# A change to a kernel

A Trainium2 kernel in raw Bass. Each change is traced through the code before it is run; then its result is given, and at the end why.

## The inputs

From the reference program:

~~~python
D_MODEL = 2048
BATCH = 1
SEQ = 256
DEPTH = 2
D_MIX = D_MODEL
D_POOL = D_MIX // 2
POOL_WINDOWS = (2, 4, 8, 16)
N_POOL_GROUPS = len(POOL_WINDOWS)
POOL_C = D_POOL // N_POOL_GROUPS
N_HEADS = 8
NOPE_DIM = 128
ROPE_DIM = 64
V_DIM = 128
D_ATT = N_HEADS * V_DIM
Q_LORA = D_MODEL // 4
KV_LORA = D_MODEL // 4
ROPE_THETA = 10000.0
Q_BLOCK = 128
D_IN = D_POOL + Q_LORA + KV_LORA + ROPE_DIM
D_FF = 5632
CONV_W = 3
PLE_DIM = 256
EPS = 1e-6
kernel_name = 'hybrid_pool_mla_convffn_ple'
_drawn_inputs = setup_inputs
def setup_inputs(seed: int = 0) -> dict:
    key = jax.random.key(seed)
    ks = jax.random.split(key, 24)
    f32 = jnp.float32
    def nrm(k, shape, fan_in):
        return jax.random.normal(k, shape, f32) * (fan_in ** -0.5)
    def gain(k, shape):
        return 1.0 + 0.02 * jax.random.normal(k, shape, f32)
    return {
        'x': jax.random.normal(ks[0], (BATCH, SEQ, D_MODEL), f32),
        'p': jax.random.normal(ks[1], (DEPTH, BATCH, SEQ, PLE_DIM), f32),
        'positions': jnp.broadcast_to(jnp.arange(SEQ, dtype=jnp.int32), (BATCH, SEQ)),
        'norm_mix_g': gain(ks[2], (DEPTH, D_MODEL)),
        'w_in': nrm(ks[3], (DEPTH, D_MODEL, D_IN), D_MODEL),
        'pool_w': nrm(ks[4], (DEPTH, N_POOL_GROUPS, POOL_C, POOL_C), POOL_C),
        'pool_scale': gain(ks[5], (DEPTH, D_POOL)),
        'q_norm_g': gain(ks[6], (DEPTH, Q_LORA)),
        'w_uq': nrm(ks[7], (DEPTH, Q_LORA, N_HEADS * (NOPE_DIM + ROPE_DIM)), Q_LORA),
        'kv_norm_g': gain(ks[8], (DEPTH, KV_LORA)),
        'w_ukv': nrm(ks[9], (DEPTH, KV_LORA, N_HEADS * (NOPE_DIM + V_DIM)), KV_LORA),
        'w_out': nrm(ks[10], (DEPTH, D_MIX, D_MODEL), D_MIX),
        'norm_ffn_g': gain(ks[11], (DEPTH, D_MODEL)),
        'w_up': nrm(ks[12], (DEPTH, D_MODEL, 2 * D_FF), D_MODEL),
        'conv_w': nrm(ks[13], (DEPTH, CONV_W, D_FF), CONV_W),
        'conv_b': 0.01 * jax.random.normal(ks[14], (DEPTH, D_FF), f32),
        'w_down': nrm(ks[15], (DEPTH, D_FF, D_MODEL), D_FF),
        'norm_ple_g': gain(ks[16], (DEPTH, D_MODEL)),
        'w_ple': nrm(ks[17], (DEPTH, PLE_DIM, D_MODEL), PLE_DIM),
        'w_ple_gate': nrm(ks[18], (DEPTH, D_MODEL, D_MODEL), D_MODEL),
        'final_norm_g': gain(ks[19], (D_MODEL,)),
    }
def setup_inputs(seed=0):
    import zlib
    import numpy as np
    out = dict(_drawn_inputs(seed))
    spreads = {}
    factors = {'norm_mix_g': 3.844,
     'pool_scale': 3.944,
     'q_norm_g': 8.0,
     'kv_norm_g': 8.0,
     'norm_ffn_g': 3.499,
     'conv_b': 8.0,
     'norm_ple_g': 8.0,
     'final_norm_g': 2.917}
    for name, (base, spread) in spreads.items():
        noise = np.random.default_rng([zlib.crc32(name.encode()), seed]).standard_normal(out[name].shape)
        drawn = base * np.exp(spread * noise) if base else spread * noise
        out[name] = __import__('jax').numpy.asarray(drawn.astype(out[name].dtype))
    for name, factor in factors.items():
        out[name] = (out[name] * factor).astype(out[name].dtype)
    return out
~~~

## The kernel

This version passes the check below. Parts that the changes do not touch are left out, as marked.

~~~python
from contextlib import ExitStack
import numpy as np
import concourse.bass as bass
from concourse import mybir
P = 128
F32 = mybir.dt.float32
F32R = mybir.dt.float32r
I32 = mybir.dt.int32
ACT = mybir.ActivationFunctionType
ALU = mybir.AluOpType
POOL_WINDOWS = (2, 4, 8, 16)
HEADS, NOPE, ROPE, VDIM = 8, 128, 64, 128
# ... lines 13 to 15 left out
CHUNK = 2048
HALF = CHUNK // 2
RAW_SLOTS = 4
HALF_SLOTS = 6
AHEAD = 4
# ... lines 21 to 26 stand in the diff
    units = d_ff // BLK
# ... lines 28 to 35 stand in the diff
    b, block = 0, {}
    for name, n in (("cq", 1), ("ckv", 1), ("kr", 1), ("pool", 2), ("qrope", 1), ("qnope", 2), ("knope", 2),
                    ("v", 2), ("poolw", 2), ("out", n_blk), ("ffn", units * (2 + n_blk)), ("ple", 2 * n_blk)):
        block[name] = b
        b += n
    j, job = 0, {}
    for name, n in (("mix", kt // 2), ("cq", 2), ("kr", 1), ("ckv", 2), ("diff", 4), ("qrope", 2),
                    ("heads", 3 * HEADS), ("ffn_norm", kt // 2), ("ffn", 4 * units), ("p", 1), ("ple_norm", kt // 2)):
# ... lines 44 to 59 stand in the diff
            last[block[name] + i] = 2 * chunk[name] + m
    for i in range(n_blk):
        last[block["ple"] - n_blk + i] = 2 * (chunk["ple"] - n_blk + i) + 1
    return dict(last=last, n_blk=n_blk, units=units, kt=kt, chunk=chunk, chunks=c, block=block, blocks=b, job=job, jobs=j)
def head_jobs(first):
    s, t, y, n = {}, {}, {}, first
    for i in range(HEADS + 2):
# ... lines 67 to 76 left out
def build(nc, x, p, positions, norm_mix_g, w_in, pool_w, pool_scale, q_norm_g, w_uq, kv_norm_g, w_ukv,
          w_out, norm_ffn_g, w_up, conv_w, conv_b, w_down, norm_ple_g, w_ple, w_ple_gate, final_norm_g, out):
    L, D, _ = w_in.shape
    S = x.shape[1]
    D_FF = w_down.shape[1]
    D_POOL = pool_scale.shape[1]
    LORA = w_uq.shape[1]
    PLE = w_ple.shape[1]
    TT = S // P
    plan = layer_plan(D, D_FF)
    N_BLK, UNITS, KT = plan["n_blk"], plan["units"], plan["kt"]
    CH, BL, JB = plan["chunk"], plan["block"], plan["job"]
    CHUNKS, BLOCKS, JOBS = plan["chunks"], plan["blocks"], plan["jobs"]
    LKT = LORA // P
    PKT = D_POOL // P
# ... lines 92 to 97 stand in the diff
    JS, JT, JY = head_jobs(JB["heads"])
    LAST = plan["last"]
    G_MIX, G_FFN, G_PLE = 0, KT, 2 * KT
    POOL_S = 3 * KT
# ... lines 102 to 108 left out
    with ExitStack() as ctx:
        def sb(name, shape, dt=F32, scope=ctx):
            return scope.enter_context(nc.sbuf_tensor(name, shape, dt))
        def sem(name):
            return ctx.enter_context(nc.semaphore(name))
        raw = sb("raw", [P, RAW_SLOTS, CHUNK])
        w_hi = sb("w_hi", [P, HALF_SLOTS, HALF], F32R)
        w_lo = sb("w_lo", [P, HALF_SLOTS, HALF], F32R)
        xa = (sb("xa_hi", [P, KT, S], F32R), sb("xa_lo", [P, KT, S], F32R))
# ... lines 118 to 130 left out
        rstd = {n: sb(f"rstd_{n}", [P, TT]) for n in ("mix", "q", "kv", "ffn", "ple", "final")}
# ... lines 132 to 152 left out
        with ExitStack() as scope:
            with ExitStack() as early:
                lat = sb("lat", [P, 2, TT, BLK], scope=early)
                kr_tok = sb("kr_tok", [P, TT, P], scope=early)
                kr_in = sb("kr_in", [P, TT, ROPE], scope=early)
# ... lines 158 to 185 left out
        acc = [ctx.enter_context(nc.psum_tensor(f"acc{i}", [P, 2, BLK], F32)) for i in range(2)]
        tps = ctx.enter_context(nc.psum_tensor("tps", [P, T_BANKS, BLK], F32))
        raw_landed = [sem(f"raw_landed{i}") for i in range(RAW_SLOTS)]
        slot_seen = sem("slot_seen")
        scores_seen = sem("scores_seen")
        hi_done = sem("hi_done")
        lo_done = sem("lo_done")
        w_used = sem("w_used")
        pair_ready = sem("pair_ready")
        acc_free = [sem(f"acc_free{i}") for i in range(2)]
# ... lines 196 to 213 left out
        sq_lat_done = sem("sq_lat_done")
        rstd_step = sem("rstd_step")
        rstd_done = sem("rstd_done")
# ... lines 217 to 222 stand in the diff
        diff_hi = sem("diff_hi")
        qr_step = sem("qr_step")
        qr_hi = sem("qr_hi")
# ... lines 226 to 244 left out
        LAT_Q, LAT_KV = 0, LKT
        DIFF = 2 * LKT
        Q_T, K_T = 0, HEADS
# ... lines 248 to 253 stand in the diff
        def scalar_of(col):
            return prm[:, col:col + 1]
        def load_x(eng, j):
            cols = slice(j * BLK, (j + 1) * BLK)
            eng.dma_start(h[:, :, cols], x.rearrange("o (t p) n -> p (o t) n", p=P)[:, :, cols]).then_inc(
                x_landed[j], 16)
        block = ctx.enter_context(nc.Block())
        @block.sync
        def _(sp):
            def load(l, c, pieces):
                slot = c % RAW_SLOTS
                sp.wait_ge(lo_done, 2 * CHUNKS * l + 2 * c + 2)
                sp.sem_inc(slot_seen, 1)
                src, width, shape = pieces
                dst = raw[:, slot, 0:width]
                if shape is not None:
                    dst = dst.rearrange("p (a b) -> p a b", b=shape)
                sp.dma_start(dst, src).then_inc(raw_landed[slot], 16)
            def rows(w, l, k0, nk, cols, n):
                view = w.rearrange("l (k p) n -> l p k n", p=P)
                return view[bass.ds(l, 1), :, bass.ds(k0, nk), bass.ds(cols, n)].rearrange("l p k n -> p (l k) n")
            def square(w, l, k4, col):
                return rows(w, l, 4 * k4, 4, col, BLK), CHUNK, BLK
# ... lines 277 to 280 left out
            for i, g in enumerate((norm_mix_g, norm_ffn_g, norm_ple_g)):
                sp.dma_start(rows_g[KT * i:KT * (i + 1)], g.rearrange("l (k p) -> k l p", p=P)).then_inc(
# ... lines 283 to 286 left out
                conv_landed, 16)
            sp.dma_start(rows_c[1][0:FKT], conv_w[:, 2].rearrange("l (k p) -> k l p", p=P)).then_inc(conv_landed, 16)
            sp.dma_start(rows_c[1][FKT:2 * FKT], conv_b.rearrange("l (k p) -> k l p", p=P)).then_inc(
# ... lines 290 to 301 stand in the diff
                        c += 1
                load(l, c, (heads_cols(w_uq, l, NOPE + ROPE, 0, LKT, NOPE, ROPE), CHUNK, ROPE))
                for i in range(2):
                    load(l, c + 1 + i, (heads_cols(w_uq, l, NOPE + ROPE, 2 * i, 2, 0, NOPE), CHUNK, NOPE))
                c += 3
                for c0 in (0, NOPE):
# ... lines 308 to 317 stand in the diff
                    c += 1
                def gate_up(l, u, c):
                    for col in (0, D_FF):
                        for k in range(KT // 4):
                            load(l, c, (rows(w_up, l, 4 * k, 4, col + u * BLK, BLK), CHUNK, BLK))
                            c += 1
                    return c
                def load_at(l, c, before, pieces):
                    slot = c % RAW_SLOTS
                    sp.wait_ge(lo_done, 2 * CHUNKS * l + 2 * before + 2 * c + 2)
                    sp.sem_inc(slot_seen, 1)
                    src, width, shape = pieces
                    sp.dma_start(raw[:, slot, 0:width].rearrange("p (a b) -> p a b", b=shape),
                                 src).then_inc(raw_landed[slot], 16)
# ... lines 332 to 354 left out
            for c in range(AHEAD // 2):
                sp.wait_ge(lo_done, 2 * CHUNKS * L + 2 * c + 2)
                sp.sem_inc(raw_landed[c % RAW_SLOTS], 16)
# ... lines 358 to 363 left out
        def _(pool):
# ... lines 365 to 427 left out
            def factor(done, src, dst, n_terms, step0, halved=False):
                k = 0
                pool.wait_ge(rstd_done, done + 1)
                if src.shape[-1] == N_BLK and len(src.shape) == 3:
                    pool.tensor_tensor(part[:, :, :], src[:, :, 0:2], src[:, :, 2:4], ALU.add).then_inc(rstd_step, 1)
# ... lines 433 to 435 left out
                    k, src = 2, mean[:, :]
                pool.tensor_tensor(mean[:, :], src, consts[:, n_terms, :], ALU.mult).then_inc(rstd_step, 1)
# ... lines 438 to 449 left out
            with pool.Fori(0, L) as l:
# ... lines 451 to 458 left out
                pool.wait_ge(t_ready, JOBS * l + JB["ffn"] + 1)
                pool.dma_start(p_tok[:, :, :], p_v[bass.ds(l, 1)].rearrange("l p t n -> p (l t) n")).then_inc(
                    p_landed, 16)
                pool.wait_ge(g_hi, UNITS * l + UNITS)
                pool.tensor_tensor(xa[1][:, 0:4, :], conv[:, :, :], xa[0][:, 0:4, :].bitcast(F32),
                                   ALU.subtract).then_inc(g_lo, 1)
# ... lines 465 to 485 left out
            pool.tensor_tensor(rstd["final"][:, :], part[:, :, 0], consts[:, C_POWER, :], ALU.pow).then_inc(
                rstd_done, 1)
        @block.scalar
        def _(act):
            copy = nc.scalar.activation
            with nc.allow_non_contiguous_dma(reason="256 positions, once"):
                act.dma_start(pos_i[:, :], positions.rearrange("o (t p) -> p (o t)", p=P)).then_inc(pos_landed, 16)
            load_x(act, 0)
            load_x(act, 1)
            def split(l, m):
# ... lines 496 to 503 stand in the diff
            act.sem_inc(sq_done, TT)
            act.wait_ge(dve_setup, DVE_REDUCED)
            copy(sin[:, :, :], red[:, 0], ACT.Sin).then_inc(act_setup, 1)
            copy(cos[:, :, :], red[:, 1], ACT.Sin).then_inc(act_setup, 1)
            copy(table_word[:, :], inv_freq[:, 0:1], ACT.Tanh)
            def gained(l, job, dst, kt, gain, done):
                act.wait_ge(t_ready, JOBS * l + job + 1)
                for i in range(2):
                    ins = copy(dst[0][:, kt + i, :], tps[:, job % T_BANKS, i * S:(i + 1) * S], ACT.Copy,
                               scale=scalar_of(gain + i))
# ... lines 514 to 529 left out
            def whole(l, b, bank, dst, done):
                copy(dst, acc[b % 2][:, bank, :], ACT.Copy).then_inc(done, 1)
            with act.Fori(0, L) as l:
# ... lines 533 to 538 left out
                steps(l, 2, 4)
                for i in range(6, 8):
# ... lines 541 to 553 stand in the diff
                            act.wait_ge(sq_lat_done, 2 * TT * l + t + 1)
                        copy(sq_lat[:, t, :], lat[:, i, t, :], ACT.Square,
                             accum_out=sumsq_lat[:, i, t:t + 1]).then_inc(sq_lat_done, 1)
                latent(0)
# ... lines 558 to 580 stand in the diff
                    for t in range(TT):
                        copy(up_[0][:, t, :], acc[b % 2][:, t, :], ACT.Copy,
                             scale=rstd["mix"][:, t:t + 1]).then_inc(upool_hi, 1)
                def diffs(i):
                    for k in range(2):
                        job = JB["diff"] + 2 * i + k
                        act.wait_ge(t_ready, JOBS * l + job + 1)
                        kt = DIFF + 4 * i + 2 * k
# ... lines 589 to 599 stand in the diff
                    else:
                        act.wait_ge(pair_ready, 5 * l + number)
                    for k in range(2):
# ... lines 603 to 620 stand in the diff
                        act.wait_ge(pair_ready, 5 * l + 3)
                    else:
# ... lines 623 to 629 stand in the diff
                    for k in range(4):
                        kt = 4 * n + k
                        copy(xb[0][:, kt, :], acc[b % 2][:, k // 2, (k % 2) * S:(k % 2 + 1) * S], ACT.Copy,
                             scale=scalar_of(POOL_S + kt)).then_inc(ypool_hi, 1)
                for i in range(HEADS + 2):
# ... lines 635 to 638 left out
                    if i >= 2:
                        act.wait_ge(t_ready, JOBS * l + JY[i - 2] + 1)
                        copy(xb[0][:, PKT + i - 2, :], tps[:, JY[i - 2] % T_BANKS, 0:S], ACT.Copy).then_inc(y_hi, 1)
                    if 1 <= i <= HEADS:
                        act.wait_ge(t_ready, JOBS * l + JT[i - 1] + 1)
                        copy(pt[0][:, :], tps[:, JT[i - 1] % T_BANKS, 0:3 * P], ACT.Copy).then_inc(pt_hi, 1)
                    if i < HEADS:
                        act.wait_ge(s_ready, HEADS * l + i + 1)
                        copy(prob[:, i % 2, 0:P], prob[:, i % 2, 0:P], ACT.Exp, bias=nmx[:, i % 2, 0:1],
# ... lines 648 to 656 stand in the diff
                        steps(l, 49 + i, 50 + i)
                def norm_job(job0, i, dst, gain):
                    gained(l, job0 + i, dst, 2 * i, gain + 2 * i, hT_hi)
                def out_job(j):
                    for i in (2 * j, 2 * j + 1):
                        norm_job(JB["ffn_norm"], i, xa, G_FFN)
# ... lines 663 to 674 left out
                def split_u(l, v, m):
                    c = m // 2
                    act.wait_ge(raw_landed[c % RAW_SLOTS],
                                l * (CHUNKS // RAW_SLOTS * 16) + v * (UNIT_CHUNKS // RAW_SLOTS * 16)
                                + (c // RAW_SLOTS * 16 + 16))
                    act.wait_ge(w_used, l * (2 * CHUNKS) + v * UNIT_HALVES + (m + 1))
                    copy(w_hi[:, half_of(m), :], raw[:, c % RAW_SLOTS, (m % 2) * HALF:(m % 2 + 1) * HALF],
                         ACT.Copy).then_inc(hi_done, 1)
                def unit(l, u, v, with_down):
# ... lines 684 to 690 left out
                    def rows_out(k, dst):
                        at_block(k)
                        for t in range(TT):
                            copy(dst[:, t, :], acc[(b0 + k) % 2][:, t, :], ACT.Copy,
                                 scale=rstd["ffn"][:, t:t + 1]).then_inc(acc_free[(b0 + k) % 2], 1)
                    if with_down:
# ... lines 697 to 699 left out
                        copy(gt[0][:, :, :], conv[:, :, :], ACT.Copy).then_inc(g_hi, 1)
# ... lines 701 to 706 left out
                    copy(sig[:, :, :], conv[:, :, :], ACT.Tanh, scale=0.5).then_inc(tanh_done, 1)
# ... lines 708 to 715 left out
                copy(xa[0][:, 0:4, :], conv[:, :, :], ACT.Copy).then_inc(g_hi, 1)
# ... lines 717 to 722 left out
                copy(ppt[0][:, :, :].rearrange("p a b -> p (a b)"), tps[:, JB["p"] % T_BANKS, :], ACT.Copy).then_inc(
# ... lines 724 to 726 left out
                def pw_out(i):
                    for k in range(2):
# ... lines 729 to 733 left out
                        for t in range(TT):
                            copy(pw[:, i, t, k * BLK:(k + 1) * BLK], acc[b % 2][:, t, :], ACT.Copy).then_inc(
                                acc_free[b % 2], 1)
                def gate_tanh(j):
# ... lines 738 to 743 left out
                    for t in range(TT):
                        copy(sg[:, j % 2, t, :], acc[b % 2][:, t, :], ACT.Tanh,
                             scale=rstd["ple"][:, t:t + 1]).then_inc(acc_free[b % 2], 1)
# ... lines 747 to 773 left out
        def _(dve):
# ... lines 775 to 781 left out
            dve.sem_inc(lo_done, 2 * RAW_SLOTS)
            dve.sem_inc(acc_free[0], 2)
# ... lines 784 to 792 left out
            dve.wait_ge(pool_setup, 10 + ROPE // 2)
# ... lines 794 to 819 left out
            dve.tensor_copy(prm[:, 0:ROWS_G], acc[1][:, 0, 0:ROWS_G]).then_inc(prm_ready, 1)
            dve.wait_ge(prm_ready, 1)
            def split(l, m, v=None):
                c = m // 2
                if v is None:
                    base = l * (2 * CHUNKS)
                else:
# ... lines 827 to 834 stand in the diff
            def lo(dst, src, hi, gain=None):
                if gain is None:
                    return dve.tensor_tensor(dst, src, hi.bitcast(F32), ALU.subtract)
                return dve.scalar_tensor_tensor(dst, src, gain, hi.bitcast(F32), ALU.mult, ALU.subtract)
            def gained(l, job, dst, kt, gain, hi_sem, value):
# ... lines 840 to 856 left out
            dve.sem_inc(acc_free[1], 2)
# ... lines 858 to 861 left out
            with dve.Fori(0, L) as l:
# ... lines 863 to 870 left out
                def latent(i):
                    dve.wait_ge(rstd_done, 5 * l + 3 + i)
                    for t in range(TT):
                        ins = dve.tensor_scalar(lat[:, i, t, :], lat[:, i, t, :],
                                                rstd[("q", "kv")[i]][:, t:t + 1], None, ALU.mult)
                    ins.then_inc(lat_norm, 1)
                latent(0)
# ... lines 878 to 886 stand in the diff
                dve.tensor_tensor(o1, x1, cos[:, :, :], ALU.mult)
                dve.tensor_tensor(kr_tmp[:, 0], x2, sin[:, :, :], ALU.mult)
                dve.tensor_tensor(o2, x2, cos[:, :, :], ALU.mult)
                dve.tensor_tensor(kr_tmp[:, 1], x1, sin[:, :, :], ALU.mult).then_inc(kr_step, 1)
                dve.wait_ge(kr_step, 3 * l + 1)
                dve.tensor_tensor(o1, o1, kr_tmp[:, 0], ALU.subtract)
# ... lines 893 to 906 stand in the diff
                        dve.wait_ge(upool_hi, 2 * TT * l + TT * i + t + 1)
                        lo(up_[1][:, t, :], acc[b % 2][:, t, :], up_[0][:, t, :],
                           rstd["mix"][:, t:t + 1]).then_inc(acc_free[b % 2], 1)
                def diffs(i):
                    for k in range(2):
                        job = JB["diff"] + 2 * i + k
                        dve.wait_ge(diff_hi, 4 * l + 2 * i + k + 1)
                        kt = DIFF + 4 * i + 2 * k
# ... lines 915 to 925 stand in the diff
                    q = acc[b % 2][:, t, :].rearrange("p (h c) -> p h c", c=ROPE)
                    o = qr_tok[:, t, :].rearrange("p (h c) -> p h c", c=ROPE)
                    tmp = [qr_tmp[:, i, :].rearrange("p (h c) -> p h c", c=half) for i in range(2)]
                    ct, st = (z[:, t, :].unsqueeze(1).broadcast_to([P, HEADS, half]) for z in (cos, sin))
                    q1, q2 = q[:, :, 0:half], q[:, :, half:ROPE]
                    o1, o2 = o[:, :, 0:half], o[:, :, half:ROPE]
# ... lines 932 to 934 left out
                    dve.tensor_tensor(tmp[1], q1, st, ALU.mult).then_inc(acc_free[b % 2], 1)
                    dve.wait_ge(qr_step, 3 * TT * l + 3 * t + 1)
                    dve.tensor_tensor(o1, o1, tmp[0], ALU.subtract).then_inc(qr_step, 1)
# ... lines 938 to 944 stand in the diff
                        two = lambda x: x[:, kt + 2 * k:kt + 2 * k + 2, :].rearrange("p a b -> p (a b)")
# ... lines 946 to 970 stand in the diff
                        kt = 4 * n + i
                        if i % 2 == 0:
                            dve.wait_ge(ypool_hi, PKT * l + kt + 2)
                        ins = lo(xb[1][:, kt, :], acc[b % 2][:, i // 2, (i % 2) * S:(i % 2 + 1) * S],
                                 xb[0][:, kt, :], scalar_of(POOL_S + kt))
                        if i % 2:
                            ins.then_inc(acc_free[b % 2], 1)
                for i in range(HEADS + 2):
# ... lines 979 to 993 left out
                    if i >= 2:
                        dve.wait_ge(y_hi, HEADS * l + i - 1)
                        lo(xb[1][:, PKT + i - 2, :], tps[:, JY[i - 2] % T_BANKS, 0:S],
                           xb[0][:, PKT + i - 2, :]).then_inc(t_done, 1)
                    if 1 <= i <= HEADS:
                        dve.wait_ge(pt_hi, HEADS * l + i)
                        lo(pt[1][:, :], tps[:, JT[i - 1] % T_BANKS, 0:3 * P], pt[0][:, :]).then_inc(t_done, 1)
                    if i < HEADS:
                        dve.wait_ge(e_done, HEADS * l + i + 1)
                        dve.reciprocal(prec[:, k, :], psums[:, k, :]).then_inc(p_rec, 1)
                        dve.wait_ge(p_rec, HEADS * l + i + 1)
# ... lines 1005 to 1013 stand in the diff
                        steps(l, 49 + i, 50 + i)
                def add_block(l, b, j, v, finished):
                    block_ready(dve, l, b, v)
                    for t in range(TT):
                        hb = h[:, t, j * BLK:(j + 1) * BLK]
                        dve.tensor_tensor(hb, acc[b % 2][:, t, :], hb, ALU.add).then_inc(acc_free[b % 2], 1)
                    if finished:
                        dve.wait_ge(acc_free[b % 2], BLOCKS * l + 2 * (b // 2 + 2))
# ... lines 1022 to 1041 left out
                def unit(l, u, vv, with_down):
# ... lines 1043 to 1055 left out
                    if with_down:
                        go(0, 2)
                        dve.wait_ge(g_hi, UNITS * l + u)
                        lo(gt[1][:, :, :], conv[:, :, :], gt[0][:, :, :]).then_inc(g_lo, 1)
# ... lines 1060 to 1116 left out
                lo(two(ppt[1]), tps[:, JB["p"] % T_BANKS, :], two(ppt[0])).then_inc(t_done, 1)
# ... lines 1118 to 1123 left out
                def gate(j):
                    b = BL["ple"] + 2 + j + 2 * (j // 2)
                    dve.wait_ge(acc_free[b % 2], BLOCKS * l + 2 * (b // 2 + 2))
                    if j % 2 == 0:
                        bp = BL["ple"] + 4 * (j // 2) + 1
                        dve.wait_ge(acc_free[bp % 2], BLOCKS * l + 2 * (bp // 2 + 2))
# ... lines 1130 to 1146 left out
                dve.tensor_copy(prm, prm_all[:, bass.ds(l + 1, 1), :].rearrange("p a b -> p (a b)")).then_inc(
# ... lines 1148 to 1162 left out
        def _(pe):
            pe.sem_inc(w_used, HALF_SLOTS)
# ... lines 1165 to 1169 left out
            def three(dst, a_hi, a_lo, b_hi, b_lo, first, last):
                pe.matmul(dst, a_hi, b_hi, start=first, stop=False)
                pe.matmul(dst, a_lo, b_hi, start=False, stop=False)
                return pe.matmul(dst, a_hi, b_lo, start=False, stop=last)
            def halves(l, m, v=None):
                base = l * (2 * CHUNKS) + (2 * RAW_SLOTS + m + 1) if v is None else \
                    l * (2 * CHUNKS) + v * UNIT_HALVES + (2 * RAW_SLOTS + m + 1)
                pe.wait_ge(lo_done, base)
                return w_hi[:, half_of(m), :], w_lo[:, half_of(m), :]
            def free_acc(l, b, v=None):
                if v is None:
                    pe.wait_ge(acc_free[b % 2], BLOCKS * l + 2 * (b // 2 + 1))
                else:
                    pe.wait_ge(acc_free[b % 2], BLOCKS * l + (2 + N_BLK) * v + 2 * (b // 2 + 1))
            def square_half(l, m, b, x, kt, first, last, v=None):
                hi, lo = halves(l, m, v)
                if first:
                    free_acc(l, b, v)
                for k in range(2):
                    cols = slice(k * BLK, (k + 1) * BLK)
                    for t in range(TT):
                        tok = slice(t * P, (t + 1) * P)
                        ins = three(acc[b % 2][:, t, :], x[0][:, kt + k, tok], x[1][:, kt + k, tok], hi[:, cols],
                                    lo[:, cols], first and k == 0, last and k == 1)
                ins.then_inc(w_used, 1)
            def square_halves(l, m, b, x, a, z, v=None):
                for i in range(a, z):
                    square_half(l, m + i, b, x, 2 * i, i == 0, i == KT // 2 - 1, v)
# ... lines 1198 to 1202 left out
            def block_split(l, b, v=None):
                if v is None:
                    pe.wait_ge(acc_free[b % 2], BLOCKS * l + 2 * (b // 2 + 2))
                else:
                    pe.wait_ge(acc_free[b % 2], BLOCKS * l + (2 + N_BLK) * v + 2 * (b // 2 + 2))
# ... lines 1208 to 1225 left out
            with pe.Fori(0, L) as l:
                m, b = 0, BL["cq"]
                for i in range(4):
                    jobs_split(l, JB["mix"] + 2 * i + 1)
                    square_halves(l, m, b, xa, 2 * i, 2 * i + 2)
                    if i < 2:
                        pe.wait_ge(x_landed[i + 2], 16)
# ... lines 1233 to 1268 stand in the diff
                    block_split(l, BL["pool"] + i)
                    for k in range(2):
                        g = 2 * i + k
                        job = JB["diff"] + g
                        bank = new_job(l, job)
                        for n in range(2):
                            f = slice((2 * k + n) * P, (2 * k + n + 1) * P)
# ... lines 1276 to 1290 left out
                for i in range(2):
                    hi, lo = halves(l, m + i)
                    for k in range(2):
                        cols = slice(k * BLK, (k + 1) * BLK)
                        for t in range(TT):
                            tok = slice(t * P, (t + 1) * P)
                            kt = 2 * i + k
                            ins = three(acc[b % 2][:, t, :], xb[0][:, LAT_Q + kt, tok], xb[1][:, LAT_Q + kt, tok],
                                        hi[:, cols], lo[:, cols], kt == 0, kt == LKT - 1)
                    ins.then_inc(w_used, 1)
                def by_feature(m, b, lat_t):
                    parts = []
                    for n in range(2):
                        free_acc(l, b + n)
                        for i in range(2):
                            for k in range(LKT):
                                if n == 0 and i == 0:
                                    parts.append(halves(l, m + k))
                                hi, lo = parts[k]
                                for bank in range(2):
                                    dst = acc[(b + n) % 2][:, bank, i * S:(i + 1) * S]
                                    hd = 4 * n + 2 * bank + i
                                    cols = slice(hd * NOPE, (hd + 1) * NOPE)
                                    ins = three(dst, hi[:, cols], lo[:, cols], xb[0][:, lat_t + k, :],
                                                xb[1][:, lat_t + k, :], k == 0, k == LKT - 1)
                                if n == 1 and i == 1:
                                    ins.then_inc(w_used, 1)
# ... lines 1318 to 1330 left out
                for n in range(2):
                    free_acc(l, b + n)
                    for k in range(LKT):
                        if n == 0:
                            parts.append(halves(l, m + k))
                        hi, lo = parts[k]
                        cols = slice(n * BLK, (n + 1) * BLK)
                        for t in range(TT):
                            tok = slice(t * P, (t + 1) * P)
                            ins = three(acc[(b + n) % 2][:, t, :], xb[0][:, LAT_KV + k, tok],
                                        xb[1][:, LAT_KV + k, tok], hi[:, cols], lo[:, cols], k == 0, k == LKT - 1)
                        if n == 1:
                            ins.then_inc(w_used, 1)
                    if n == 0:
                        ins.then_inc(pair_ready, 1)
                def scores(i):
                    bank = new_job(l, JS[i]) if i > 0 else tps[:, JS[0] % T_BANKS]
                    for t in range(TT):
                        tok = slice(t * P, (t + 1) * P)
                        nk = (t + 1) * P
# ... lines 1351 to 1364 left out
                def probs(i):
                    pe.wait_ge(p_norm, HEADS * l + i + 1)
                    bank = new_job(l, JT[i])
                    for n in range(3):
                        ins = pe.transpose(bank[:, n * P:(n + 1) * P], prob[:, i % 2, n * P:(n + 1) * P],
                                           ident[:, :])
# ... lines 1371 to 1389 stand in the diff
                for i in range(HEADS + 2):
                    if i < HEADS:
                        scores(i)
                    if 2 <= i <= HEADS:
                        outputs(i - 2)
                    if 1 <= i <= HEADS:
# ... lines 1396 to 1428 left out
                def down(m, b, g, v=None):
                    for i in range(2):
                        hi, lo = halves(l, m + i, v)
                        if i == 0:
                            free_acc(l, b, v)
                        for k in range(2):
                            cols = slice(k * BLK, (k + 1) * BLK)
                            for t in range(TT):
                                tok = slice(t * P, (t + 1) * P)
# ... lines 1438 to 1440 left out
                        ins.then_inc(w_used, 1)
# ... lines 1442 to 1537 left out
~~~

## The check

Each version is built for the chip and then run in the instruction-level simulator with its race detector on. The run must end, and the outputs must be finite and agree with the reference within bounds. A version can fail by a data race, a semaphore race, a deadlock, NaN or inf, wrong values, a read of memory that it has not written, or a refusal by the build. The simulator fills memory that was never written with NaN and refuses most reads of bytes that still belong to an earlier tile.

## Change 1, to the kernel above

~~~diff
--- before.py
+++ after.py
@@ -21,6 +21,7 @@
 POOL_SETUP = 44 + 4 * len(POOL_WINDOWS) + 4 * len(POOL_WINDOWS)
 DVE_REDUCED = 18
 BLK = 512
+LATE = (6, 6, 4)
 T_BANKS = 4
 def layer_plan(d_model, d_ff):
     n_blk = d_model // BLK
@@ -28,8 +29,8 @@
     kt = d_model // P
     per_block = kt // 4
     c, chunk = 0, {}
-    for name, n in (("cq", per_block), ("ckv", per_block), ("kr", 1), ("pool", 2 * per_block), ("uq", 3),
-                    ("ukv", 4), ("poolw", 2), ("out", n_blk * per_block), ("ffn", units * 3 * per_block),
+    for name, n in (("cq", per_block), ("ckr", 6), ("pool", 2 * per_block), ("uq", 3),
+                    ("ukv", 4), ("poolw", 1), ("out", n_blk * per_block), ("ffn", units * 3 * per_block),
                     ("ple", n_blk * per_block + 2)):
         chunk[name] = c
         c += n
@@ -44,16 +45,17 @@
         job[name] = j
         j += n
     last = {}
-    for name, n in (("cq", 1), ("ckv", 1), ("pool", 2)):
+    for name, n in (("cq", 1), ("pool", 2)):
         for i in range(n):
             last[block[name] + i] = 2 * (chunk[name] + (i + 1) * per_block) - 1
-    last[block["kr"]] = 2 * chunk["kr"]
+    last[block["ckv"]] = 2 * chunk["ckr"] + 5
+    last[block["kr"]] = 2 * chunk["ckr"] + 11
     last[block["qrope"]] = 2 * chunk["uq"] + 1
     last[block["qnope"] + 1] = 2 * chunk["uq"] + 5
     last[block["knope"] + 1] = 2 * chunk["ukv"] + 3
     last[block["v"] + 1] = 2 * chunk["ukv"] + 7
     for i in range(2):
-        last[block["poolw"] + i] = 2 * (chunk["poolw"] + i)
+        last[block["poolw"] + i] = 2 * chunk["poolw"] + i
     for name, ends in (("out", (11, 15, 23, 31)), ("ffn", (7, 15, 23, 31, 33, 35, 37, 39)),
                        ("ple", (1, 1, 9, 17, 19, 19, 27, 35))):
         for i, m in enumerate(ends):
@@ -92,6 +94,9 @@
     UNIT_CHUNKS = 3 * (KT // 4)
     UNIT_HALVES = 2 * UNIT_CHUNKS
     SCALE = float(NOPE + ROPE) ** -0.5
+    LW = (LORA + ROPE) // 2
+    KVR = LORA - LW
+    assert 3 * LW <= HALF and sum(LATE) == KT
     assert TT == 2 and LORA == BLK and D_POOL == 2 * BLK and PLE == 2 * P and LKT == 4
     assert CHUNKS % RAW_SLOTS == 0 and 2 * CHUNKS % HALF_SLOTS == 0 and UNIT_CHUNKS % RAW_SLOTS == 0
     assert BLOCKS % 2 == 0 and JOBS % T_BANKS == 0
@@ -217,6 +222,7 @@
         lat_norm = sem("lat_norm")
         hT_hi = sem("hT_hi")
         lat_hi = sem("lat_hi")
+        kr_out = sem("kr_out")
         kr_step = sem("kr_step")
         kr_hi = sem("kr_hi")
         upool_hi = sem("upool_hi")
@@ -248,6 +254,10 @@
         HJ = KT // 2
         def half_of(m):
             return m % HALF_SLOTS
+        def span(m):
+            i = m // 2 - CH["ckr"]
+            n = LATE[i % len(LATE)] // 2 * LW if 0 <= i < 2 * len(LATE) else HALF
+            return (m % 2) * n, n
         def block_ready(eng, l, b, v=None):
             base = l * (2 * CHUNKS) if v is None else l * (2 * CHUNKS) + v * UNIT_HALVES
             eng.wait_ge(w_used, base + (HALF_SLOTS + LAST[b] + 1))
@@ -290,12 +300,14 @@
                 conv_landed, 16)
             with sp.Fori(0, L) as l:
                 c = CH["cq"]
-                for col in (D_POOL, D_POOL + LORA):
-                    for k in range(KT // 4):
-                        load(l, c, square(w_in, l, k, col))
-                        c += 1
-                load(l, c, (rows(w_in, l, 0, KT, D_POOL + 2 * LORA, ROPE), KT * ROPE, ROPE))
-                c += 1
+                for k in range(KT // 4):
+                    load(l, c, square(w_in, l, k, D_POOL))
+                    c += 1
+                for col in (D_POOL + LORA, D_POOL + LORA + LW):
+                    k0 = 0
+                    for nk in LATE:
+                        load(l, c, (rows(w_in, l, k0, nk, col, LW), nk * LW, LW))
+                        k0, c = k0 + nk, c + 1
                 for col in (0, BLK):
                     for k in range(KT // 4):
                         load(l, c, square(w_in, l, k, col))
@@ -308,10 +320,8 @@
                     for i in range(2):
                         load(l, c, (heads_cols(w_ukv, l, NOPE + VDIM, 2 * i, 2, c0, NOPE), CHUNK, NOPE))
                         c += 1
-                for i in range(2):
-                    src = pool_w[bass.ds(l, 1), 2 * i:2 * i + 2].rearrange("l g (k p) n -> p (l g k) n", p=P)
-                    load(l, c, (src, HALF, 2 * P))
-                    c += 1
+                load(l, c, (pool_w[bass.ds(l, 1)].rearrange("l g (k p) n -> p (l g k) n", p=P), CHUNK, 2 * P))
+                c += 1
                 for j, k in ([(j, k) for k0 in (0, 2) for j in (0, 1) for k in (k0, k0 + 1)]
                              + [(j, k) for j in (2, 3) for k in range(4)]):
                     load(l, c, square(w_out, l, k, j * BLK))
@@ -496,8 +506,8 @@
                 c = m // 2
                 act.wait_ge(raw_landed[c % RAW_SLOTS], l * (CHUNKS // RAW_SLOTS * 16) + (c // RAW_SLOTS * 16 + 16))
                 act.wait_ge(w_used, l * (2 * CHUNKS) + m + 1)
-                copy(w_hi[:, half_of(m), :], raw[:, c % RAW_SLOTS, (m % 2) * HALF:(m % 2 + 1) * HALF],
-                     ACT.Copy).then_inc(hi_done, 1)
+                at, n = span(m)
+                copy(w_hi[:, half_of(m), 0:n], raw[:, c % RAW_SLOTS, at:at + n], ACT.Copy).then_inc(hi_done, 1)
             def steps(l, a, b):
                 for m in range(a, b):
                     split(l, m + AHEAD)
@@ -541,13 +551,20 @@
                     mix_job(l, i)
                 steps(l, 4, 8)
                 def latent(i):
-                    b = BL["cq"] + i
+                    b = BL["cq"] + 2 * i
                     block_ready(act, l, b)
                     if i == 0:
                         act.wait_ge(rstd_done, 5 * l + 2)
-                    for t in range(TT):
-                        copy(lat[:, i, t, :], acc[b % 2][:, t, :], ACT.Copy,
-                             scale=rstd["mix"][:, t:t + 1]).then_inc(acc_free[b % 2], 1)
+                        for t in range(TT):
+                            copy(lat[:, i, t, :], acc[b % 2][:, t, :], ACT.Copy,
+                                 scale=rstd["mix"][:, t:t + 1]).then_inc(acc_free[b % 2], 1)
+                    else:
+                        for t in range(TT):
+                            copy(kr_in[:, t, :], acc[b % 2][:, t, KVR:LW], ACT.Copy,
+                                 scale=rstd["mix"][:, t:t + 1]).then_inc(kr_out, 1)
+                        for t in range(TT):
+                            copy(lat[:, i, t, LW:LORA], acc[b % 2][:, t, 0:KVR], ACT.Copy,
+                                 scale=rstd["mix"][:, t:t + 1]).then_inc(acc_free[b % 2], 1)
                     for t in range(TT):
                         act.wait_ge(acc_free[b % 2], BLOCKS * l + 2 * (b // 2 + 1) + t + 1)
                         if i == 1:
@@ -558,23 +575,22 @@
                 steps(l, 8, 12)
                 for i in range(2):
                     gained(l, JB["cq"] + i, xb, LAT_Q + 2 * i, G_Q + 2 * i, lat_hi)
-                steps(l, 12, 16)
-                latent(1)
-                steps(l, 16, 18)
-                b = BL["kr"]
+                steps(l, 12, 14)
+                b = BL["ckv"]
                 block_ready(act, l, b)
                 for t in range(TT):
-                    ins = copy(kr_in[:, t, :], acc[b % 2][:, t, 0:ROPE], ACT.Copy,
-                               scale=rstd["mix"][:, t:t + 1])
-                    ins.then_inc(acc_free[b % 2], 1)
-                steps(l, 18, 20)
+                    copy(lat[:, 1, t, 0:LW], acc[b % 2][:, t, 0:LW], ACT.Copy,
+                         scale=rstd["mix"][:, t:t + 1]).then_inc(acc_free[b % 2], 1)
+                steps(l, 14, 20)
+                latent(1)
+                steps(l, 20, 26)
                 act.wait_ge(t_ready, JOBS * l + JB["kr"] + 1)
                 bank = tps[:, JB["kr"] % T_BANKS, 0:S]
                 copy(krt[0][0:ROPE, 0, :], bank[0:ROPE], ACT.Copy)
                 copy(krt[0][ROPE:P, 1, :], bank[ROPE:P], ACT.Copy).then_inc(kr_hi, 1)
                 for i in range(2):
                     gained(l, JB["ckv"] + i, xb, LAT_KV + 2 * i, G_KV + 2 * i, lat_hi)
-                steps(l, 20, 26)
+                steps(l, 26, 28)
                 def pooled(i):
                     b = BL["pool"] + i
                     block_ready(act, l, b)
@@ -589,11 +605,11 @@
                         copy(xb[0][:, kt:kt + 2, :].rearrange("p a b -> p (a b)"), tps[:, job % T_BANKS, :],
                              ACT.Copy).then_inc(diff_hi, 1)
                 pooled(0)
-                steps(l, 26, 28)
+                steps(l, 28, 30)
                 diffs(0)
-                steps(l, 28, 34)
+                steps(l, 30, 36)
                 pooled(1)
-                steps(l, 34, 38)
+                steps(l, 36, 40)
                 def qk(b, kt, number=None):
                     if number is None:
                         block_ready(act, l, b)
@@ -603,18 +619,18 @@
                         whole(l, b, k, xa[0][:, kt + 2 * k:kt + 2 * k + 2, :].rearrange("p a b -> p (a b)"), qk_hi)
                 qk(BL["qnope"], Q_T, 1)
                 qk(BL["qnope"] + 1, Q_T + 4)
-                steps(l, 38, 40)
+                steps(l, 40, 42)
                 diffs(1)
-                steps(l, 40, 42)
+                steps(l, 42, 44)
                 qk(BL["knope"], K_T, 2)
                 qk(BL["knope"] + 1, K_T + 4)
-                steps(l, 42, 44)
+                steps(l, 44, 46)
                 for i in range(2):
                     job = JB["qrope"] + i
                     act.wait_ge(t_ready, JOBS * l + job + 1)
                     copy(qrt[0][:, 2 * i:2 * i + 2, :].rearrange("p a b -> p (a b)"), tps[:, job % T_BANKS, :],
                          ACT.Copy).then_inc(qr_hi, 1)
-                steps(l, 44, 46)
+                steps(l, 46, 48)
                 for i in range(2):
                     b = BL["v"] + i
                     if i == 0:
@@ -623,7 +639,7 @@
                         block_ready(act, l, b)
                     for t in range(TT):
                         whole(l, b, t, v[0][:, t, i * BLK:(i + 1) * BLK], v_hi)
-                steps(l, 46, 48)
+                steps(l, 48, 50)
                 def pool_rows(n):
                     b = BL["poolw"] + n
                     block_ready(act, l, b)
@@ -648,9 +664,7 @@
                              scale=SCALE, accum_out=psums[:, i % 2, 0:1])
                         copy(prob[:, i % 2, P:3 * P], prob[:, i % 2, P:3 * P], ACT.Exp, bias=nmx[:, i % 2, 1:2],
                              scale=SCALE, accum_out=psums[:, i % 2, 1:2]).then_inc(e_done, 1)
-                    if i == 0:
-                        steps(l, 48, 50)
-                    elif i == 1:
+                    if i == 1:
                         pool_rows(1)
                         steps(l, 50, 51)
                     elif i <= HEADS:
@@ -827,8 +841,9 @@
                     base = l * (2 * CHUNKS) + v * UNIT_HALVES
                 dve.wait_ge(hi_done, base + (m + 1))
                 dve.wait_ge(w_used, base + (m + 1))
-                dve.tensor_tensor(w_lo[:, half_of(m), :], raw[:, c % RAW_SLOTS, (m % 2) * HALF:(m % 2 + 1) * HALF],
-                                  w_hi[:, half_of(m), :].bitcast(F32), ALU.subtract).then_inc(lo_done, 1)
+                at, n = span(m)
+                dve.tensor_tensor(w_lo[:, half_of(m), 0:n], raw[:, c % RAW_SLOTS, at:at + n],
+                                  w_hi[:, half_of(m), 0:n].bitcast(F32), ALU.subtract).then_inc(lo_done, 1)
             def steps(l, a, b):
                 for m in range(a, b):
                     split(l, m + AHEAD)
@@ -878,9 +893,8 @@
                 steps(l, 10, 12)
                 for i in range(2):
                     gained(l, JB["cq"] + i, xb, LAT_Q + 2 * i, G_Q + 2 * i, lat_hi, 4 * l + i + 1)
-                steps(l, 12, 18)
-                latent(1)
-                dve.wait_ge(acc_free[BL["kr"] % 2], BLOCKS * l + 2 * (BL["kr"] // 2 + 2))
+                steps(l, 12, 20)
+                dve.wait_ge(kr_out, TT * l + TT)
                 half = ROPE // 2
                 x1, x2 = kr_in[:, :, 0:half], kr_in[:, :, half:ROPE]
                 o1, o2 = kr_tok[:, :, 0:half], kr_tok[:, :, half:ROPE]
@@ -893,14 +907,16 @@
                 dve.tensor_tensor(o2, o2, kr_tmp[:, 1], ALU.add).then_inc(kr_step, 1)
                 dve.wait_ge(kr_step, 3 * l + 2)
                 dve.tensor_copy(kr_tok[:, :, ROPE:P], kr_tok[:, :, 0:ROPE]).then_inc(kr_step, 1)
-                steps(l, 18, 20)
+                steps(l, 20, 22)
+                latent(1)
+                steps(l, 22, 26)
                 dve.wait_ge(kr_hi, l + 1)
                 bank = tps[:, JB["kr"] % T_BANKS, 0:S]
                 lo(krt[1][0:ROPE, 0, :], bank[0:ROPE], krt[0][0:ROPE, 0, :])
                 lo(krt[1][ROPE:P, 1, :], bank[ROPE:P], krt[0][ROPE:P, 1, :]).then_inc(t_done, 1)
                 for i in range(2):
                     gained(l, JB["ckv"] + i, xb, LAT_KV + 2 * i, G_KV + 2 * i, lat_hi, 4 * l + 3 + i)
-                steps(l, 20, 26)
+                steps(l, 26, 28)
                 def pooled(i):
                     b = BL["pool"] + i
                     for t in range(TT):
@@ -915,11 +931,11 @@
                         two = lambda x: x[:, kt:kt + 2, :].rearrange("p a b -> p (a b)")
                         lo(two(xb[1]), tps[:, job % T_BANKS, :], two(xb[0])).then_inc(t_done, 1)
                 pooled(0)
-                steps(l, 26, 28)
+                steps(l, 28, 30)
                 diffs(0)
-                steps(l, 28, 34)
+                steps(l, 30, 36)
                 pooled(1)
-                steps(l, 34, 36)
+                steps(l, 36, 38)
                 b = BL["qrope"]
                 block_ready(dve, l, b)
                 for t in range(TT):
@@ -938,7 +954,7 @@
                     dve.wait_ge(acc_free[b % 2], BLOCKS * l + 2 * (b // 2 + 1) + t + 1)
                     dve.tensor_tensor(o2, o2, tmp[1], ALU.add).then_inc(qr_step, 1)
                     dve.wait_ge(qr_step, 3 * TT * l + 3 * t + 3)
-                steps(l, 36, 38)
+                steps(l, 38, 40)
                 def qk(b, kt, number):
                     for k in range(2):
                         dve.wait_ge(qk_hi, 8 * l + number + k + 1)
@@ -946,25 +962,25 @@
                         lo(two(xa[1]), acc[b % 2][:, k, :], two(xa[0])).then_inc(acc_free[b % 2], 1)
                 qk(BL["qnope"], Q_T, 0)
                 qk(BL["qnope"] + 1, Q_T + 4, 2)
-                steps(l, 38, 40)
+                steps(l, 40, 42)
                 diffs(1)
-                steps(l, 40, 42)
+                steps(l, 42, 44)
                 qk(BL["knope"], K_T, 4)
                 qk(BL["knope"] + 1, K_T + 4, 6)
-                steps(l, 42, 44)
+                steps(l, 44, 46)
                 for i in range(2):
                     job = JB["qrope"] + i
                     dve.wait_ge(qr_hi, 2 * l + i + 1)
                     two = lambda x: x[:, 2 * i:2 * i + 2, :].rearrange("p a b -> p (a b)")
                     lo(two(qrt[1]), tps[:, job % T_BANKS, :], two(qrt[0])).then_inc(t_done, 1)
-                steps(l, 44, 46)
+                steps(l, 46, 48)
                 for i in range(2):
                     b = BL["v"] + i
                     for t in range(TT):
                         dve.wait_ge(v_hi, 4 * l + 2 * i + t + 1)
                         lo(v[1][:, t, i * BLK:(i + 1) * BLK], acc[b % 2][:, t, :],
                            v[0][:, t, i * BLK:(i + 1) * BLK]).then_inc(acc_free[b % 2], 1)
-                steps(l, 46, 48)
+                steps(l, 48, 50)
                 def pool_rows(n):
                     b = BL["poolw"] + n
                     for i in range(4):
@@ -1005,9 +1021,7 @@
                         dve.tensor_scalar(prob[:, k, 0:P], prob[:, k, 0:P], prec[:, k, 0:1], None, ALU.mult)
                         dve.tensor_scalar(prob[:, k, P:3 * P], prob[:, k, P:3 * P], prec[:, k, 1:2], None,
                                           ALU.mult).then_inc(p_norm, 1)
-                    if i == 0:
-                        steps(l, 48, 50)
-                    elif i == 1:
+                    if i == 1:
                         pool_rows(1)
                         steps(l, 50, 51)
                     elif i <= HEADS:
@@ -1233,36 +1247,41 @@
                         pe.wait_ge(h_ready, 3 * N_BLK * l + i + 3)
                         turn_h(l, JB["mix"], 4 + 2 * i)
                         turn_h(l, JB["mix"], 5 + 2 * i)
-                m, b = 8, BL["ckv"]
-                square_halves(l, m, b, xa, 0, 4)
+                def late_half(i, blk):
+                    hi, lo = halves(l, 2 * CH["ckr"] + 6 * blk + i)
+                    b = BL["ckv"] + blk
+                    if i == 0:
+                        free_acc(l, b)
+                    nk = LATE[i // 2] // 2
+                    kt = sum(LATE[:i // 2]) + (i % 2) * nk
+                    for k in range(kt, kt + nk):
+                        cols = slice((k - kt) * LW, (k - kt + 1) * LW)
+                        for t in range(TT):
+                            tok = slice(t * P, (t + 1) * P)
+                            ins = three(acc[b % 2][:, t, 0:LW], xa[0][:, k, tok], xa[1][:, k, tok], hi[:, cols],
+                                        lo[:, cols], k == 0, k == KT - 1)
+                    ins.then_inc(w_used, 1)
+                for i in range(4):
+                    late_half(i, 0)
                 def turn_lat(i, job):
                     pe.wait_ge(lat_norm, 2 * l + i + 1)
                     for k in range(2):
                         turn(l, job + k, lambda t, n: lat[:, i, t, :].rearrange("p (f k) -> p f k", k=LKT)[
                             :, :, 2 * k + n])
                 turn_lat(0, JB["cq"])
-                square_halves(l, m, b, xa, 4, 8)
-                m, b = 2 * CH["kr"], BL["kr"]
-                hi, lo = halves(l, m)
-                free_acc(l, b)
-                for t in range(TT):
-                    tok = slice(t * P, (t + 1) * P)
-                    for k in range(KT):
-                        if (t, k) == (TT - 1, KT - 1):
-                            halves(l, m + 1)
-                        cols = slice(k * ROPE, (k + 1) * ROPE)
-                        ins = three(acc[b % 2][:, t, 0:ROPE], xa[0][:, k, tok], xa[1][:, k, tok], hi[:, cols],
-                                    lo[:, cols], k == 0, k == KT - 1)
-                ins.then_inc(w_used, 2)
+                for i in range(4, 6):
+                    late_half(i, 0)
+                for i in range(6):
+                    late_half(i, 1)
                 m, b = 2 * CH["pool"], BL["pool"]
-                square_halves(l, m, b, xa, 0, 2)
+                square_halves(l, m, b, xa, 0, 5)
                 pe.wait_ge(kr_step, 3 * l + 3)
                 bank = new_job(l, JB["kr"])
                 for t in range(TT):
                     ins = pe.transpose(bank[:, t * P:(t + 1) * P], kr_tok[:, t, :], ident[:, :])
                 ins.then_inc(t_ready, 1)
                 turn_lat(1, JB["ckv"])
-                square_halves(l, m, b, xa, 2, 8)
+                square_halves(l, m, b, xa, 5, 8)
                 def diffs(i):
                     if i == 0:
                         pe.wait_ge(pool_setup, POOL_SETUP)
@@ -1371,19 +1390,17 @@
                     ins.then_inc(t_ready, 1)
                 def pool_out(i):
                     b = BL["poolw"] + i
-                    hi, lo = halves(l, 2 * (CH["poolw"] + i))
+                    hi, lo = halves(l, 2 * CH["poolw"] + i)
                     free_acc(l, b)
                     for g in range(2):
                         for n in range(2):
                             dst = acc[b % 2][:, g, n * S:(n + 1) * S]
                             for k in range(2):
-                                if g == n == k == 1:
-                                    halves(l, 2 * (CH["poolw"] + i) + 1)
                                 cols = slice((2 * g + k) * S + n * P, (2 * g + k) * S + (n + 1) * P)
                                 d = DIFF + 4 * i + 2 * g + k
                                 ins = three(dst, hi[:, cols], lo[:, cols], xb[0][:, d, :], xb[1][:, d, :], k == 0,
                                             k == 1)
-                    ins.then_inc(w_used, 2)
+                    ins.then_inc(w_used, 1)
                 jobs_split(l, JB["qrope"] + 1)
                 block_split(l, BL["v"])
                 m_out, b_out = 2 * CH["out"], BL["out"]
~~~

### Trace

1. Hunks in order.
 - `LATE = (6, 6, 4)` is added.
 - `layer_plan`: chunks `ckv` and `kr` become `ckr` (6), `poolw` goes from 2 to 1, and the `last` entries change.
 - `LW`, `KVR` and an assert; semaphore `kr_out`; `span(m)`.
 - SP loads: `w_in` columns in two strips of `LW`; `pool_w` in one chunk.
 - ACT `split` uses `span`. `latent(1)` reads block `kr`, and block `ckv` gets its own copies. Steps are renumbered by 2. The `i == 0` branch of the head loop is removed.
 - DVE: the same, with the rope waiting on `kr_out`.
 - PE: `late_half` replaces the ckv and kr code; `pool_out` takes one half per block.

2. Plan. Old total: 4+4+1+8+3+4+2+16+528+18 = 588. New total: 4+6+8+3+4+1+16+528+18 = 588. 588 % 4 = 0 and 1176 % 6 = 0, so both asserts hold. Starts are ckr 4, pool 10, uq 18, ukv 21, poolw 25, out 26. In halves: ckr 8..19, pool 20..35, uq 36..41, ukv 42..49, poolw 50..51, out from 52. `last` gives ckv 13, kr 19, pool 27 and 35, qrope 37, poolw 50 and 51. These match the halves consumed.

3. Shapes. LW = 288 and KVR = 224. The strips are columns 1536..1824 and 1824..2112, and D_IN is 2112. Chunk widths are 1728, 1728, 1152, all under 2048. Half widths are 864, 864, 576. Does PE read unwritten `w_hi` columns? `late_half` uses nk = 3,3,3,3,2,2 and kt = 0,3,6,9,12,14, with columns ending at nk*288 = 864 or 576, exactly what `span` gives. `start` is at k = 0 and `stop` at k = 15, one bank per t, 288 fp32 within 512. Closed. `pool_w`: 4*2*256 = 2048, with half 50 holding groups 0,1 and half 51 groups 2,3; `(2 * g + k) * S` stays below 1024. Closed.

4. `acc_free`. Blocks are cq 0, ckv 1, kr 2, pool 3 and 4. With the initial 2, block 2 needs `acc_free[0]` >= 4, supplied by `latent(0)`. Block 3 needs `acc_free[1]` >= 4, supplied by the ckv copies. Block 4 needs `acc_free[0]` >= 6, supplied by the two copies of `acc[..., 0:KVR]`, which follow the `kr_in` copies on the same FIFO engine. ACT's waits in `latent(1)` are for 4+t+1 = 5 and 6. Reachable.

5. Does the Square of `lat[:, 1, t, :]` read columns 0:LW too early? Its wait covers the later copy into LW:LORA. The earlier copy into 0:LW was issued before that on ScalarE, whose queue the Trainium skill describes as strict FIFO. Queue order alone is not completion, but the printed code also signals only the last of several copies (`krt[0]` then `kr_hi`), and a later ACT completion stands for earlier ones there. At least `steps(l, 14, 20)` also separates the two. This is a minor residual doubt, not the leading one.

6. Rope. DVE waits for `kr_out` >= 2l+2; ACT makes two increments per layer, right after writing `kr_in`. `kr_step` still gets 3 per layer. Closed by `dve.wait_ge(kr_out, TT * l + TT)`.

7. Deadlock around the late blocks. A split of half m needs half m-6 used. ACT after `steps(l, 14, 20)` has split up to 23, needing 17 used; block 2 covers halves 14..19 and its accumulator is free. After `steps(l, 20, 26)` it has split up to 29, needing 23 used. PE uses 20..24 before waiting for `kr_step`, so that holds. Half 24's lo comes from DVE's `steps(l, 20, 22)`, which follows the rope. `latent(1)` on DVE waits on statistics from ACT's `latent(1)`, which precedes ACT's `steps(l, 20, 26)`. PE half 25 comes after `turn_lat(1)`, and ACT's `steps(l, 26, 28)` (halves 30, 31, needing 25) comes after it has taken the ckv jobs. No cycle.

8. Step coverage from there on: 28..30, 30..36, 36..40, 40..42, 42..44, 44..46, 46..48, and after the v block `steps(l, 48, 50)`. `steps(l, a, b)` calls `split(l, m + AHEAD)`, so halves up to 49+4 = 53 are split before `pool_rows(0)` and the head loop. DVE reaches the same point.

9. Head loop. What does i = 0 do now? Before: `if i == 0: steps(l, 48, 50)`, `elif i == 1:`, `elif i <= HEADS: steps(l, 49 + i, 50 + i)`. After: `if i == 1: ... elif i <= HEADS:`. For i = 0 the first test fails and 0 <= 8 holds, so `steps(l, 49, 50)` runs, which is `split(l, 53)` a second time. i = 1 runs `steps(l, 50, 51)` (half 54), i = 2 half 55, i = 8 half 61. Half 53 is therefore split twice, on ACT and on DVE alike.

10. Counts at l = 0. After the first split of 53, `hi_done` = 54 and `lo_done` = 8+54 = 62. The repeat needs `raw_landed` and `w_used` >= 54, both already met, so nothing blocks it. It leaves `hi_done` = 55 and `lo_done` = 63, one above plan.

11. Half 54, slot 54 % 6 = 0. ACT at i = 1 runs `pool_rows(1)` and then writes `w_hi[:, 0, :]`, bringing `hi_done` to 56. DVE waits for `hi_done` >= 54+1 = 55, already met by the duplicate of 53. Does another wait order DVE behind ACT's write? At i = 1 DVE waits for `e_done` and for `ypool_hi` in `pool_rows(1)`; ACT raises both before its split of 54. `w_used` >= 55 comes from PE and says nothing about that write. So DVE's read of `w_hi[:, 0, 0:n]` and ACT's write of the same bytes are unordered.

12. The same shift hits the others. PE's `halves(l, 54)` waits for `lo_done` >= 8+54+1 = 63, met by the duplicate. SP's load of chunk c waits for `lo_done` >= 2c+2, now reached one half early, so it may overwrite the second half of a `raw` slot that DVE still has to read.

13. Does it become a deadlock instead? The surplus only makes later `hi_done` and `lo_done` waits easier; it adds one per layer. No wait loses an increment. Both semaphores have one incrementing engine each in the printed lines, so the wait is early rather than met by competing increments.

14. Weighing. The re-cut of the weights, the accumulator counts and the rope are consistent. The certain fault is the fallthrough of i = 0 into `elif i <= HEADS`, which repeats half 53 and makes every later handshake one half early. On any schedule DVE's read of `w_hi` slot 0 for half 54 has no edge from ACT's write. With the race detector on, a data race is the forecast; wrong values would be the consequence if it went undetected.

Verdict before the run: it fails with a data race (chance of passing: 4 in 100).

### Result

The version failed with a data race.

~~~text
RaceCondition: Single-core race (core 0)
READ(raw) without proper synchronization with prior op WRITE(raw) that updates raw_landed2 to 128, but this READ only waited on raw_landed2 >= 112. The prior op is SDMA packets on HWDGE queue of SP (qSPDynamicHW) engines 0,1,2,3,4,5,6,7,8,9,10,11,12,13,14,15 (#37 on engine 0).
Prior Instruction I-344 :  SP DMACopy out=[dt.float32@raw_set+4096:[[8192, 128], [512, 4], [1, 512]], R64[SP_bcreg0_lo:SP_bcreg0_hi]] in=[dt.float32@in_w_out_set:R[SP_tmp_342][[2048, 128], [262144, 4], [1, 512]], R64[SP_bcreg0_lo:SP_bcreg0_hi]] queue=qSPDynamicHW mode=Copy oob_is_err=True cce_op=AluOpType.bypass single_packet=False ant_dge_precooked=True  update:S[raw_landed2]+=16
Current Instruction I-1575 : ACT Activation wait:S[w_used]>=R[Activation_tmp_1555] out=[dt.float32r@w_hi_set+5120:[[6144, 128], [1, 1024]]] in=[dt.float32@raw_set+5120:[[8192, 128], [1, 1024]], 0, 1, 0] func=ActivationFunctionType.Copy  update:S[hi_done]++1
~~~

## Trying a fix

Step 9 found the fault. ACT's I-1575 is the repeated split of half 53 (raw slot 2, `w_hi` slot 5), waiting for `raw_landed2` >= 112. SP's I-344, chunk 30, raises it to 128. Both `elif i <= HEADS` branches, ACT's and DVE's, must exclude i = 0.

~~~diff
--- before.py
+++ after.py
@@ -668,5 +668,5 @@
                         pool_rows(1)
                         steps(l, 50, 51)
-                    elif i <= HEADS:
+                    elif 1 < i <= HEADS:
                         steps(l, 49 + i, 50 + i)
                 def norm_job(job0, i, dst, gain):
@@ -1025,5 +1025,5 @@
                         pool_rows(1)
                         steps(l, 50, 51)
-                    elif i <= HEADS:
+                    elif 1 < i <= HEADS:
                         steps(l, 49 + i, 50 + i)
                 def add_block(l, b, j, v, finished):
~~~

At i = 0 no split runs; i = 1 takes half 54 and i = 2 to 8 take 55 to 61, so each half is split once and `hi_done` and `lo_done` return to plan. No buffer or semaphore is added. The remaining risk is a fault later in the head loop or in layer 1 that the early stop hid; the re-cut strips, the accumulator counts and the rope agree on paper, so a pass is likely. Chance of passing: 90 in 100.

The patched version passed the check.

The pass confirms that, with i = 0 excluded on ACT and on DVE, the check finds nothing further in either layer; the patched version was not run on a chip. The patch cures the fault. It adds no wait and gives up neither an overlap nor any part of the change. The two hunks were run only together, so neither is proven alone.

## Why change 1 failed

The deciding rule is in the code: a `raw` slot may be read only between its own landing and the `lo_done` count that releases it to SP. Nothing orders the second split of half 53 before the refill that this release allows. Before the change the `i == 0` branch kept index 0 out of the last test. A chip could be harmed: the DMA's data may land under the copy, and half 53 may be rebuilt from chunk 30.

The trace in hindsight. The trace's forecast of a data race was right, and step 9 decided it. The pair that the trace ranked first, `w_hi` slot 0 at half 54, is not the one reported. Step 10 saw that the repeat's waits are "already met, so nothing blocks it", but did not set `lo_done` = 62 after the first split against SP's wait for chunk 30, 2*30+2 = 62. That gives the reported pair earlier, at i = 0.

Step 14 is false in "every later handshake one half early": after the repeat in layer 1 the surplus is two. Step 2 is false in its totals: with BLK = 512, `units` is 5632/512 = 11, so the ffn chunks are 11*3*4 = 132, not 528, and both totals are 192, not 588. Its conclusions stand, since 192 % 4 = 0 and 384 % 6 = 0, and the starts and `last` values that it lists do not depend on the ffn count.

The further races of steps 11 and 12 follow from the surplus. They were not run separately; the patch removes their source. The patched version's pass settles step 5's doubt for the simulator only, and bears out steps 3, 4, 6 and 7.

To carry over. When a branch is removed from an if/elif chain over a loop index, run the freed index through the remaining conditions. If a ring-buffer step then repeats, compare its wait with the count at which the producer refills that slot.
